# A change to a kernel

A Trainium2 kernel in raw Bass. Each change is traced through the code before it is run; then its result is given, and at the end why.

## The inputs

From the reference program:

~~~python
D_MODEL = 2048
BATCH = 1
SEQ = 512
DEPTH = 1
DEC_BATCH = 1
DEC_SEQ = 64
PAST_LEN = 128
CHUNK = 64
N_META = 16
HEAD_DIM = 64
MIX_WIDTH = D_MODEL
FOX_WIDTH = MIX_WIDTH // 2
SWA_WIDTH = MIX_WIDTH - FOX_WIDTH
N_FOX_HEADS = FOX_WIDTH // HEAD_DIM
N_SWA_HEADS = SWA_WIDTH // HEAD_DIM
N_SWA_KV = N_SWA_HEADS // 4
SWA_GROUP = N_SWA_HEADS // N_SWA_KV
SWA_KV_WIDTH = N_SWA_KV * HEAD_DIM
WINDOW = 128
WINDOW_CHUNKS = WINDOW // CHUNK
N_BUCKETS = 32
MAX_DISTANCE = 128
Q_BLOCK = 128
ALPHA = (2 * DEPTH) ** 0.25
BETA = (8 * DEPTH) ** -0.25
LN_EPS = 1e-5
NEG = -1e30
SCALE = HEAD_DIM ** -0.5
SPLIT_SIZES = (FOX_WIDTH, FOX_WIDTH, FOX_WIDTH, FOX_WIDTH, N_FOX_HEADS,
               SWA_WIDTH, SWA_KV_WIDTH, SWA_KV_WIDTH, SWA_WIDTH)
IN_COLS = sum(SPLIT_SIZES)
kernel_name = "hybrid_fox_swa_streaming_step"
_drawn_inputs = setup_inputs
def setup_inputs(seed: int = 0) -> dict:
    key = jax.random.key(seed)
    ks = jax.random.split(key, 16)
    swa_len = min(WINDOW, PAST_LEN)
    f32 = jnp.float32
    return {
        "x_prompt": jax.random.normal(ks[0], (BATCH, SEQ, D_MODEL), f32),
        "x_sample": jax.random.normal(ks[1], (DEC_BATCH, DEC_SEQ, D_MODEL), f32),
        "cache_fox_k": jax.random.normal(ks[2], (DEPTH, DEC_BATCH, PAST_LEN, N_FOX_HEADS, HEAD_DIM), f32),
        "cache_fox_v": jax.random.normal(ks[3], (DEPTH, DEC_BATCH, PAST_LEN, N_FOX_HEADS, HEAD_DIM), f32),
        "cache_fox_logf": jax.nn.log_sigmoid(2.0 + jax.random.normal(ks[4], (DEPTH, DEC_BATCH, PAST_LEN, N_FOX_HEADS), f32)),
        "cache_swa_k": jax.random.normal(ks[5], (DEPTH, DEC_BATCH, swa_len, N_SWA_KV, HEAD_DIM), f32),
        "cache_swa_v": jax.random.normal(ks[6], (DEPTH, DEC_BATCH, swa_len, N_SWA_KV, HEAD_DIM), f32),
        "meta_tokens": jax.random.normal(ks[7], (N_META, D_MODEL), f32),
        "w_in": jax.random.normal(ks[8], (DEPTH, D_MODEL, IN_COLS), f32) * D_MODEL ** -0.5,
        "b_forget": 2.0 + 0.5 * jax.random.normal(ks[9], (DEPTH, N_FOX_HEADS), f32),
        "swa_sinks": 0.5 * jax.random.normal(ks[10], (DEPTH, N_SWA_HEADS), f32),
        "rel_bias": 0.1 * jax.random.normal(ks[11], (N_BUCKETS, N_SWA_HEADS), f32),
        "w_out": jax.random.normal(ks[12], (DEPTH, MIX_WIDTH, D_MODEL), f32) * (MIX_WIDTH ** -0.5 * BETA),
        "ln_g": 1.0 + 0.05 * jax.random.normal(ks[13], (DEPTH, D_MODEL), f32),
        "ln_b": 0.02 * jax.random.normal(ks[14], (DEPTH, D_MODEL), f32),
    }
def setup_inputs(seed=0):
    import zlib
    import numpy as np
    out = dict(_drawn_inputs(seed))
    spreads = {}
    factors = {'cache_fox_k': 4.382,
     'cache_fox_v': 3.027,
     'cache_fox_logf': 8.0,
     'swa_sinks': 52.661,
     'rel_bias': 24.237,
     'ln_b': 2.793}
    for name, (base, spread) in spreads.items():
        noise = np.random.default_rng([zlib.crc32(name.encode()), seed]).standard_normal(out[name].shape)
        drawn = base * np.exp(spread * noise) if base else spread * noise
        out[name] = __import__('jax').numpy.asarray(drawn.astype(out[name].dtype))
    for name, factor in factors.items():
        out[name] = (out[name] * factor).astype(out[name].dtype)
    return out
~~~

## The kernel

This version passes the check below. Parts that the changes do not touch are left out, as marked.

~~~python
# ... lines 1 to 5 stand in the diff
F32 = mybir.dt.float32
F32R = mybir.dt.float32r
ALU = mybir.AluOpType
ACT = mybir.ActivationFunctionType
AX = mybir.AxisListType.X
P = 128
D_MODEL = 2048
SEQ, DEC_SEQ, PAST, N_META = 512, 64, 128, 16
HD, CHUNK = 64, 64
N_HEADS = 16
WINDOW = 128
N_BUCKETS, MAX_DISTANCE = 32, 128
SCALE = HD ** -0.5
ALPHA = 2.0 ** 0.25
LN_EPS = 1e-5
NEG = -1e30
KO = D_MODEL // P
TOK = N_META + SEQ + DEC_SEQ
NQ = SEQ + DEC_SEQ
# ... lines 25 to 30 stand in the diff
PROJ_TILES = 4 * FOX_PAIRS + 2 * 2 + 2 * SWA_PAIRS
NT = D_MODEL // 512
# ... lines 33 to 39 left out
SLOTS = 4
# ... lines 41 to 47 left out
UNITS = [(index, head) for index in range(5) for head in range(2)]
QTILE = [3, 2, 1, 0, 4]
V_NEW, V_CACHE = 5, 6
# ... lines 51 to 63 left out
class Fox:
# ... lines 65 to 69 left out
    def first(u):
        return 2 * u if u < 2 else u + 2
    @staticmethod
    def keys(tile):
        return N_META + P * (tile + 1) if tile < 4 else PAST + DEC_SEQ
    @staticmethod
    def score_pieces(tile):
        return [(0, 272), (272, 528)] if tile == 3 else [(0, Fox.keys(tile))]
# ... lines 78 to 86 stand in the diff
        return [(P * j, P) for j in range(4)], [(P * 4, N_META), (NEW, DEC_SEQ)]
    @staticmethod
    def value_copies():
        return (P, 0, 2, 0, 0), (P, 2, 2, 0, 2), (N_META, 4, 1, 1, 0), (DEC_SEQ, V_NEW, 1, 1, 1)
class Swa:
# ... lines 92 to 96 left out
    def first(u):
        return u
    @staticmethod
    def keys(tile):
        return {0: N_META + P, 4: PAST + DEC_SEQ}.get(tile, 2 * P)
    @staticmethod
    def score_pieces(tile):
        return [(0, Swa.keys(tile))]
# ... lines 105 to 114 stand in the diff
    @staticmethod
    def value_copies():
        return (N_META, 0, 1, 0, 0), (P, 1, 3, 0, 1), (P, 4, 1, 1, 0), (DEC_SEQ, V_NEW, 1, 1, 1)
class Stretch:
    def __init__(self, tiles, n0, own=None, pair=None, kv=None, kind=None, g=None, kvs=None,
                 turn_before=None, keep=False, first=False, final=False):
        self.tiles, self.n0, self.own, self.pair, self.kv = tiles, n0, own, pair, kv
        self.kind, self.g, self.kvs = kind, g, kvs
        self.turn_before, self.keep, self.first, self.final = turn_before, keep, first, final
# ... lines 124 to 141 left out
    def at(self, plan, s):
        return [u for u in range(10) if self.kind and plan[u] == s]
    def bank(self, k, h):
        return 2 + h if self.first and k == 1 else h
    def score_bank(self, p):
        return 5 if self.final else 2 + p % 2
    def turn_bank(self, p):
        return 6 if self.final else 4 + p % 2
    def value_bank(self, u):
        return 7 if self.final else 6 + u % 2
    def heads_bank(self, part):
        return (6 if self.final else 4) + part
def build(nc, xT, w_all, w_ff, b_f, lf_cache, k_cache, v_cache, sinks, rel, keep_k, keep_v,
          x_p, x_s, ln_g, ln_b, y_p, y_s, fkT, fvT, lf_out, skT, svT, kept_k, kept_v):
    ctx = ExitStack()
    with ctx:
        place = [(nc.sbuf_base + 63) // 64 * 64]
        def sb(name, shape, dt, at=None):
            size = int(np.prod(shape[1:])) * 4
            if at is None:
                at = place[0]
                place[0] += (size + 31) // 32 * 32
            return nc.alloc_sbuf_tensor_at(name, shape, dt, offset=at)
        def sem(name):
            return ctx.enter_context(nc.semaphore(name))
# ... lines 167 to 170 left out
        LOW = SEQ + 2 * DEC_SEQ
# ... lines 172 to 176 left out
        x_raw = sb("x_raw", [P, KO, TOK], F32)
        mixT = sb("mixT", [P, KO, TOK], F32, at=stage_at)
        rows = sb("rows", [P, MT, D_MODEL], F32, at=stage_at)
        attention_at = place[0] = stage_at + MT * D_MODEL * 4
# ... lines 181 to 205 stand in the diff
        neg_max, total, recip = small[:, 0:5], small[:, 8:13], small[:, 16:21]
        sink_exp, sink_pair, neg_sink = small[:, 24:29], small[:, 32:34], small[:, 34:36]
        wff_parts = sb("wff_parts", [P, KO, 3, N_HEADS], F32R, at=cbc_at + TOK * 4)
        wff = o_nat[:, 0:2, :].rearrange("p a (b c) -> p (a b) c", c=N_HEADS)
        bias_rows, relT, lfc = pt[0:16, 0, 0:3, :], pt[0:16, 1, 0, 0:32], pt[0:16, 1, 1, :]
# ... lines 211 to 214 left out
        cT = sb("cT", [N_HEADS, C_LEN], F32, at=gates_at + 5 * TOK * 4)
        ones = cbc[0:16, 0, 0:TOK]
        lfT = kT[0:16, :]
# ... lines 218 to 227 left out
        ps = ctx.enter_context(nc.psum_tensor("ps", [P, 8, 512], F32))
# ... lines 229 to 234 left out
        wff_high, wff_low = sem("wff_high"), sem("wff_low")
        w_half_loaded = [sem(f"w_half_loaded{i}") for i in range(4)]
        w_loaded = [sem("w_loaded0"), sem("w_loaded1")]
        x_high, x_low = sem("x_high"), sem("x_low")
        w_high, w_low = sem("w_high"), sem("w_low")
        projected = [sem("projected0"), sem("projected1")]
        evacuated = [sem("evacuated0"), sem("evacuated1")]
        gates_joined = sem("gates_joined")
        gates_summed, gate_step, gate_exp = sem("gates_summed"), sem("gate_step"), sem("gate_exp")
        c_ready, c_stored, cq_turned, cq_ready = (sem(n) for n in ("c_ready", "c_stored", "cq_turned", "cq_ready"))
# ... lines 245 to 250 stand in the diff
        kc_high, kc_split = sem("kc_high"), sem("kc_split")
        k_stored, v_stored, kept_stored = sem("k_stored"), sem("v_stored"), sem("kept_stored")
        pair_terms = sem("pair_terms")
        silu_tanh = sem("silu_tanh")
        scored, score_read, masked, max_ready = sem("scored"), sem("score_read"), sem("masked"), sem("max_ready")
        max_raw, exp_done, sink_done, total_done, recip_done = (
            sem(n) for n in ("max_raw", "exp_done", "sink_done", "total_done", "recip_done"))
        turned, turned_read = sem("turned"), sem("turned_read")
        valued, value_read = sem("valued"), sem("value_read")
        heads_turned, gated = sem("heads_turned"), sem("gated")
        v_turned, v_ready = sem("v_turned"), sem("v_ready")
        mix_high, mix_low = sem("mix_high"), sem("mix_low")
        rows_loaded, norm_loaded = sem("rows_loaded"), sem("norm_loaded")
        out_tile_done = sem("out_tile_done")
        out_summed, residual, stat_done = sem("out_summed"), sem("residual"), sem("stat_done")
        moments_ready, root_ready, rstd_ready, eps_ready, centred, normed = (
# ... lines 267 to 273 stand in the diff
                run(Stretch("vgqk", 4 * g, own=Fox, pair=g, kv=g, kind=Fox, g=g - 1, kvs=g))
            for m in range(2):
# ... lines 276 to 292 left out
        def head_rows(head):
            return slice(HD * head, HD * head + HD)
# ... lines 295 to 313 left out
        def _(sp):
            sp.dma_start(wff, w_ff).then_inc(wff_loaded, 16)
            for what, i in opening:
                if what == "x":
                    sp.dma_start(x_raw[:, x_part(i), :], xT[:, x_part(i), :]).then_inc(x_loaded[i], 16)
                else:
                    slot, a = w_part(i)
# ... lines 321 to 347 left out
        def _(pool):
            pool.dma_start(kept_k, keep_k).then_inc(kept_stored, 16)
            pool.dma_start(kept_v, keep_v).then_inc(kept_stored, 16)
# ... lines 351 to 364 stand in the diff
            pool.dma_start(c_rows, cT[:]).then_inc(c_stored, 16)
            pool.dma_start(lf_out, lfT).then_inc(lf_stored, 16)
            pool.wait_ge(c_stored, 16)
            pool.wait_ge(bias_stored, 16)
            def load_bias(g):
                for i, (a, b, lo, hi) in enumerate(((0, CHUNK, 0, 3 * CHUNK), (CHUNK, P, CHUNK, 2 * P))):
                    base = rel_copies[bass.ds(2 * g - 2 * FOX_PAIRS, 2), a, P - 1 - a + lo:P - a + lo]
                    src = bass.AP(tensor=base.tensor, offset=base.offset,
                                  ap=[[REL - 1, b - a], [P * REL, 2], [1, hi - lo]])
                    pool.dma_start(bias[a:b, :, lo:hi], src).then_inc(row_terms_loaded, 16)
            def run(st):
# ... lines 376 to 381 left out
                if kv is not None:
                    for h in range(2):
                        pool.wait_ge(evacuated[h], st.n0 + 1)
                    row = (kv if st.own is Fox else kv - FOX_PAIRS) * P
# ... lines 386 to 388 left out
                if st.own is Fox:
                    pool.wait_ge(c_stored, 16)
                    if before:
                        pool.wait_ge(score_read, Fox.base(g))
                    pool.sem_inc(pool_passed, 1)
                    for head in range(2):
                        pool.dma_start(cbc[:, head, :], c_rows[bass.ds(2 * g + head, 1), :]
                                       .rearrange("a n -> (a n)").partition_broadcast(P)
                                       ).then_inc(row_terms_loaded, 16)
# ... lines 398 to 403 stand in the diff
                        pool.wait_ge(scored, st.kind.base(st.g) + st.kind.PIECES)
                    pool.sem_inc(pool_passed, 1)
                    pool.dma_start(kc[:], k_cache[bass.ds(kv, 1)].rearrange("a p n -> p (a n)")
# ... lines 407 to 409 left out
                    pool.sem_inc(pool_passed, 1)
# ... lines 411 to 419 left out
            for m in range(MT):
# ... lines 421 to 423 left out
                src = x_p[m * P:(m + 1) * P, :] if m < 4 else x_s
# ... lines 425 to 428 left out
        def _(act):
# ... lines 430 to 438 left out
            def evacuate(st, k, h):
                tile, n = st.tiles[k], st.n0 + k
                act.wait_ge(projected[h], n + 1)
                first, width = span(tile, h)
                src = ps[:, st.bank(k, h), 0:width]
                if tile == "g":
                    if h == 1:
                        act.wait_ge(evacuated[0], n + 1)
                    nc.scalar.activation(g_tmp[:], src, ACT.Tanh, scale=0.5).then_inc(silu_tanh, 1)
# ... lines 448 to 455 stand in the diff
                    if h == 0 and st.kind is not None:
                        act.wait_ge(stored, 16 * st.kv)
                    if h == 0 and st.first and tile == "k":
                        act.wait_ge(lf_stored, 16)
                    if tile == "k":
                        for head in range(2):
                            for to in (head_rows(0), head_rows(1)):
                                nc.scalar.activation(k2[to, head, first:first + width],
                                                     ps[head_rows(head), st.bank(k, h), 0:width], ACT.Copy)
                    nc.scalar.activation(dst[:, first:first + width], src, ACT.Copy).then_inc(evacuated[h], 1)
            def cached_high(st):
# ... lines 467 to 512 stand in the diff
                    if what == "x":
                        act.wait_ge(x_loaded[i], 16)
                        nc.scalar.activation(xh[:, x_part(i), :], x_raw[:, x_part(i), :], ACT.Copy
                                             ).then_inc(x_high, 1)
                    else:
                        slot, a = w_part(i)
                        act.wait_ge(w_half_loaded[i], 16)
                        nc.scalar.activation(wh[slot][:, a], w_raw[slot][:, a], ACT.Copy).then_inc(w_high, 1)
# ... lines 521 to 583 left out
            for i, m in enumerate(last_order):
# ... lines 585 to 589 left out
                nc.scalar.activation(rstd[r, 0, m:m + 1], moments[r, m, 1:2], ACT.Sqrt,
                                     bias=eps[r, :]).then_inc(root_ready, 1)
        @block.vector
        def _(dve):
# ... lines 594 to 598 left out
            def silu(st, k, h):
                dve.wait_ge(silu_tanh, 2 * st.pair + h + 1)
                nc.vector.scalar_tensor_tensor(out=at_pair(st.pair, h * (NQ // 2), NQ // 2), in0=g_tmp[:],
                                               scalar=1.0, in1=ps[:, st.bank(k, h), 0:NQ // 2], op0=ALU.add,
                                               op1=ALU.mult).then_inc(evacuated[h], 1)
            def low_parts(st, k, h):
                first, width = span(st.tiles[k], h)
                if st.tiles[k] == "q":
                    first -= N_META
# ... lines 608 to 626 stand in the diff
            def read_out(st, k, h):
                if st.tiles[k] == "g":
                    silu(st, k, h)
                elif st.tiles[k] in "qk":
                    low_parts(st, k, h)
# ... lines 632 to 639 stand in the diff
                    nc.vector.tensor_scalar(neg_sink, src, -1.0, None, ALU.mult).then_inc(pair_terms, 1)
                dve.wait_ge(pair_terms, 2 * st.g + 2)
            def scores(st, u):
# ... lines 643 to 649 stand in the diff
                    dve.wait_ge(turned, st.kind.base(st.g) + st.kind.first(u - SLOTS + 1))
                if u == 0:
                    dve.wait_ge(row_terms_loaded, 32 * st.g + 32)
# ... lines 653 to 692 stand in the diff
                for i, (first, width) in enumerate(((0, SEQ), (SEQ, DEC_SEQ))):
                    dve.wait_ge(heads_turned, 2 * g + i + 1)
                    m = at_pair(g, first, width)
                    nc.vector.scalar_tensor_tensor(out=m, in0=ps[:, st.heads_bank(i), 0:width], scalar=0.5, in1=m,
                                                   op0=ALU.mult, op1=ALU.mult).then_inc(gated, 1)
            def keep_values(st):
                for rows_, b0, n, bank, j in st.own.value_copies():
                    dve.wait_ge(v_turned, 2 * st.kv + bank + 1)
# ... lines 701 to 703 left out
            def bias_table():
                for a, b, bucket in bias_runs():
                    ins = nc.vector.tensor_copy(bias_rows[:, a:b],
                                                relT[:, bucket:bucket + 1].broadcast_to([16, b - a]))
# ... lines 708 to 713 stand in the diff
                for what, i in opening:
                    if what == "x":
                        dve.wait_ge(x_high, i + 1)
                        nc.vector.tensor_tensor(xl[:, x_part(i), :], x_raw[:, x_part(i), :],
                                                xh[:, x_part(i), :].bitcast(F32), ALU.subtract).then_inc(x_low, 1)
                    else:
                        slot, a = w_part(i)
# ... lines 721 to 746 left out
            def gate_sums():
                dve.wait_ge(gate_step, 5)
                dve.wait_ge(gate_exp, 2)
                nc.vector.scalar_tensor_tensor(out=wk, in0=az, scalar=1e-30, in1=wk, op0=ALU.max,
                                               op1=ALU.mult).then_inc(gate_step, 1)
                dve.wait_ge(gate_step, 6)
                nc.vector.scalar_tensor_tensor(out=wk, in0=wk, scalar=1.0, in1=e, op0=ALU.min,
                                               op1=ALU.mult).then_inc(gate_step, 1)
                dve.wait_ge(gate_step, 7)
                nc.vector.scalar_tensor_tensor(out=lfT, in0=z, scalar=0.0, in1=wk, op0=ALU.min,
                                               op1=ALU.subtract).then_inc(gate_step, 1)
# ... lines 758 to 765 stand in the diff
                    nc.vector.tensor_tensor_scan(out, ones[:, 0:n], src, start, ALU.mult,
                                                 ALU.add).then_inc(c_ready, 1)
            def keep_gates():
# ... lines 769 to 771 left out
                nc.vector.tensor_copy(cq[0:DEC_SEQ, 4, :], ps[0:DEC_SEQ, O_BANK, 64:80]).then_inc(cq_ready, 1)
# ... lines 773 to 779 left out
            def run(st):
# ... lines 781 to 786 left out
                for s in range(st.begin, st.end + 1):
# ... lines 788 to 805 left out
                        gate_heads(st, st.g)
                    if s == st.v_at:
# ... lines 808 to 814 stand in the diff
                            mixed_low(ko)
            whole(dve, run)
# ... lines 817 to 819 left out
            def add_residual(nt, i, m, bank):
                dve.wait_ge(out_summed, MT * nt + i + 1)
                row = at_column_tile(m, nt)
                if m == MT - 1:
                    dve.wait_ge(sample_joined, nt + 1)
                    high = sample_high[P - DEC_SEQ:, :]
# ... lines 826 to 878 left out
        def _(pe):
# ... lines 880 to 886 left out
            def products(st, k, h, chunks):
                first, width = span(st.tiles[k], h)
# ... lines 889 to 896 left out
            def opening_products(st):
# ... lines 898 to 900 left out
                    return range(x_part(i).start, KO if i == X_PARTS - 3 else x_part(i).stop)
                pe.wait_ge(wff_low, 1)
# ... lines 903 to 909 stand in the diff
                        for h in range(2):
                            half = slice(h * (TOK // 2), (h + 1) * (TOK // 2))
# ... lines 912 to 923 left out
                    products(st, 1, h, range(x_part(X_PARTS - 2).start, KO))
            def turn_gates():
# ... lines 926 to 968 stand in the diff
                    if st.kind is Swa:
                        pe.wait_ge(gated, 2 * st.g)
                for i, piece in enumerate(st.kind.blocks(tile)):
# ... lines 972 to 987 stand in the diff
                    pe.wait_ge(v_cached, 16 * st.kvs)
# ... lines 989 to 1002 stand in the diff
                if g is st.turn_before:
                    pe.wait_ge(v_ready, 4 * st.kvs)
                for index in (3, 2, 1, 0):
# ... lines 1006 to 1013 stand in the diff
                if st.kind:
                    pe.wait_ge(gated, 2 * st.g + (0 if st.keep else 2))
                for bank, blocks in enumerate(st.own.value_blocks()):
# ... lines 1017 to 1020 left out
            def out_group(tile, slot, ko, m, bank):
# ... lines 1022 to 1026 left out
                else:
                    high, low = (mix_parts[:, ko, a:a + P] for a in (m * P, LOW + m * P))
# ... lines 1029 to 1097 left out
def head_columns():
    fox = list(range(N_HEADS))
    group = N_HEADS // 4
    swa = [8 * m + group * e + p for m in range(2) for p in range(4) for e in range(2)]
    return fox, swa
def kernel(x_prompt, x_sample, cache_fox_k, cache_fox_v, cache_fox_logf, cache_swa_k, cache_swa_v,
# ... lines 1104 to 1107 left out
    width = N_HEADS * HD
# ... lines 1109 to 1111 left out
    def columns(first, heads):
        return np.concatenate([np.arange(first + HD * h, first + HD * h + HD) for h in heads])
    order = []
    for g in range(FOX_PAIRS):
        order += [columns(c, fox[2 * g:2 * g + 2]) for c in (fv, fg, fq, fk)]
    for m in range(2):
        for p in range(4):
            pair = swa[2 * (4 * m + p):2 * (4 * m + p) + 2]
            gates_queries = [columns(c, pair) for c in (sg, sq)]
            if p == 0:
                values, keys = (columns(c, (2 * m, 2 * m + 1)) for c in (sv, sk))
# ... lines 1123 to 1160 left out
    ins, args = {}, {}
# ... lines 1162 to 1183 left out
~~~

## The check

Each version is built for the chip and then run in the instruction-level simulator with its race detector on. The run must end, and the outputs must be finite and agree with the reference within bounds. A version can fail by a data race, a semaphore race, a deadlock, NaN or inf, wrong values, a read of memory that it has not written, or a refusal by the build. The simulator fills memory that was never written with NaN and refuses most reads of bytes that still belong to an earlier tile.

## Change 1, to the kernel above

~~~diff
--- before.py
+++ after.py
@@ -1,5 +1,4 @@
 from contextlib import ExitStack
-from itertools import groupby
 import numpy as np
 import concourse.bass as bass
 from concourse import mybir
@@ -25,6 +24,7 @@
 NEW = N_META + SEQ
 C_LEN = NEW + PAST + DEC_SEQ
 C_SAMPLE = NEW
+KEYS = NEW + DEC_SEQ + PAST
 FOX_PAIRS = SWA_PAIRS = N_HEADS // 2
 PAIRS = FOX_PAIRS + SWA_PAIRS
 KV_SETS = FOX_PAIRS + 2
@@ -78,9 +78,9 @@
     @staticmethod
     def blocks(tile):
         if tile == 4:
-            return [[(0, PAST, V_CACHE, 0), (PAST, DEC_SEQ, V_NEW, 0)]]
-        each = [(P * j, P, j, 0) for j in range(tile + 1)]
-        each += [(P * (tile + 1), N_META, tile + 1, P - 32 if tile else 0)]
+            return [[(0, P, V_NEW), (DEC_SEQ, P, V_CACHE)]]
+        each = [(P * j, P, j) for j in range(tile + 1)]
+        each += [(P * (tile + 1), N_META, tile + 1)]
         return [each[:4], each[4:]] if tile == 3 else [each]
     @staticmethod
     def value_blocks():
@@ -105,10 +105,15 @@
     @staticmethod
     def blocks(tile):
         if tile == 4:
-            return [[(0, PAST, V_CACHE, 0), (PAST, DEC_SEQ, V_NEW, 0)]]
+            return [[(0, P, V_NEW), (DEC_SEQ, P, V_CACHE)]]
         if tile == 0:
-            return [[(0, N_META, 0, 0), (N_META, P, 1, 0)]]
-        return [[(0, P, tile, 0), (P, P, tile + 1, 0)]]
+            return [[(N_META, P, 1), (0, N_META, 0)]]
+        return [[(0, P, tile), (P, P, tile + 1)]]
+    @staticmethod
+    def bias_parts(tile):
+        if tile == 4:
+            return [(0, DEC_SEQ, PAST), (DEC_SEQ, PAST, 0)]
+        return [(0, Swa.keys(tile), 2 * P - Swa.keys(tile))]
     @staticmethod
     def value_blocks():
         return ([(0, N_META)] + [(N_META + P * j, P) for j in range(3)], [(N_META + 3 * P, P), (NEW, DEC_SEQ)])
@@ -181,25 +186,24 @@
         cqp = sb("cqp", [P, 5, 2], F32)
         kT = sb("kT", [P, TOK], F32)
         vT = sb("vT", [P, TOK], F32)
-        q2 = sb("q2", [P, 2, NQ], F32R)
-        k2 = sb("k2", [P, 2, TOK], F32R)
-        kc2 = sb("kc2", [P, 2, PAST], F32R)
-        kc_low = sb("kc_low", [P, PAST], F32R)
+        q2 = sb("q2", [P, 2 * NQ + DEC_SEQ], F32R)
+        k2 = sb("k2", [P, 2, KEYS], F32R)
+        k_low = sb("k_low", [P, 2, KEYS], F32R)
         spare_at = stage_at + KO * TOK * 4
-        k_low = sb("k_low", [P, TOK], F32R, at=spare_at)
-        kc = sb("kc", [P, PAST], F32, at=spare_at + TOK * 4)
+        kc = sb("kc", [P, PAST], F32, at=spare_at)
+        pt_meta = sb("pt_meta", [P, 2, P], F32, at=spare_at + 512)
+        g_tmp = sb("g_tmp", [P, NQ // 2], F32, at=spare_at + 1536)
+        cq = sb("cq", [P, 5, N_HEADS], F32, at=spare_at + 2688)
+        sink = sb("sink", [P, N_HEADS], F32, at=spare_at + 3008)
         v_nat = sb("v_nat", [P, 7, P], F32)
         tb = sb("tb", [P, SLOTS, N_META + SEQ], F32)
-        pt = sb("pt", [P, 2, 5, P], F32)
+        pt = sb("pt", [P, 2, 4, P], F32)
         cbc_at = place[0]
         cbc = sb("cbc", [P, 2, C_LEN], F32)
-        bias = sb("bias", [P, 2, 2 * P], F32)
+        bias = sb("bias", [P, 2, 2 * P], F32, at=cbc_at)
         o_nat = sb("o_nat", [P, 5, P], F32)
-        g_tmp = sb("g_tmp", [P, NQ // 2], F32)
-        cq = sb("cq", [P, 5, N_HEADS], F32)
         ident = sb("ident", [P, P], F32)
         causal = sb("causal", [P, P], F32)
-        sink = sb("sink", [P, N_HEADS], F32)
         small = sb("small", [P, 64], F32)
         bf = sb("bf", [N_HEADS, 1], F32)
         assert place[0] <= nc.sbuf_usable_end, place[0]
@@ -245,6 +249,7 @@
         lf_stored = sem("lf_stored")
         bias_made, bias_stored, bias_copied = sem("bias_made"), sem("bias_stored"), sem("bias_copied")
         constants, ones_made = sem("constants"), sem("ones_made")
+        zeros, bias_masked = sem("zeros"), sem("bias_masked")
         row_terms_loaded = sem("row_terms_loaded")
         k_cached, v_cached = sem("k_cached"), sem("v_cached")
         q_high, k_split = sem("q_high"), sem("k_split")
@@ -267,7 +272,7 @@
             sem(n) for n in ("moments_ready", "root_ready", "rstd_ready", "eps_ready", "centred", "normed"))
         sample_joined, sample_added = sem("sample_joined"), sem("sample_added")
         y_stored = sem("y_stored")
-        pool_passed, pe_passed = sem("pool_passed"), sem("pe_passed")
+        pool_passed = sem("pool_passed")
         def whole(engine, run):
             run(Stretch("vgqk", 0, own=Fox, pair=0, kv=0, first=True))
             with engine.Fori(1, FOX_PAIRS) as g:
@@ -351,14 +356,20 @@
             nc.gpsimd.memset(ident[:], 0.0).then_inc(constants, 1)
             nc.gpsimd.memset(causal[:], 0.0).then_inc(constants, 1)
             pool.wait_ge(constants, 2)
-            nc.gpsimd.memset(bias[0:CHUNK, :, 3 * CHUNK:], NEG).then_inc(constants, 1)
-            pool.wait_ge(constants, 3)
-            nc.gpsimd.memset(bias[CHUNK:P, :, 0:CHUNK], NEG).then_inc(constants, 1)
-            pool.wait_ge(constants, 4)
             nc.gpsimd.affine_select(out=ident[:], in_=ident[:], compare_op=ALU.not_equal, fill=1.0, base=0,
                                     pattern=[[-1, P]], channel_multiplier=1).then_inc(constants, 1)
             nc.gpsimd.affine_select(out=causal[:], in_=causal[:], compare_op=ALU.is_ge, fill=NEG, base=0,
                                     pattern=[[-1, P]], channel_multiplier=1).then_inc(constants, 1)
+            nc.gpsimd.memset(q2[:, 2 * NQ:].bitcast(F32), 0.0).then_inc(zeros, 1)
+            nc.gpsimd.memset(pt_meta[:], 0.0).then_inc(zeros, 1)
+            nc.gpsimd.memset(v_nat[:, 4:6, :], 0.0).then_inc(zeros, 1)
+            nc.gpsimd.memset(cq[:], 0.0).then_inc(zeros, 1)
+            pool.wait_ge(constants, 4)
+            pool.wait_ge(zeros, 4)
+            nc.gpsimd.memset(k_low[HD:P, 0, :].bitcast(F32), 0.0).then_inc(zeros, 1)
+            pool.wait_ge(zeros, 5)
+            nc.gpsimd.memset(k_low[0:HD, 1, :].bitcast(F32), 0.0).then_inc(zeros, 1)
+            pool.wait_ge(zeros, 6)
             pool.wait_ge(bias_made, 1)
             pool.dma_start(rel_rows, bias_rows).then_inc(bias_stored, 16)
             pool.wait_ge(c_ready, 3)
@@ -398,6 +409,11 @@
                 if st.own is Swa:
                     pool.wait_ge(score_read, Swa.base(g))
                     pool.sem_inc(pool_passed, 1)
+                    if st.kind is Fox:
+                        nc.gpsimd.memset(bias[0:CHUNK, :, 3 * CHUNK:], NEG).then_inc(bias_masked, 1)
+                        pool.wait_ge(bias_masked, 1)
+                        nc.gpsimd.memset(bias[CHUNK:P, :, 0:CHUNK], NEG).then_inc(bias_masked, 1)
+                        pool.wait_ge(bias_masked, 2)
                     load_bias(g)
                 if kv is not None:
                     if before:
@@ -448,8 +464,9 @@
                 elif tile == "q":
                     for head in range(2):
                         r = head_rows(head)
-                        ins = nc.scalar.activation(q2[r, head, first - N_META:first - N_META + width],
-                                                   ps[r, st.bank(k, h), 0:width], ACT.Copy, scale=SCALE)
+                        at = head * NQ + first - N_META
+                        ins = nc.scalar.activation(q2[r, at:at + width], ps[r, st.bank(k, h), 0:width], ACT.Copy,
+                                                   scale=SCALE)
                     ins.then_inc(q_high, 1)
                 else:
                     dst, stored = (kT, k_stored) if tile == "k" else (vT, v_stored)
@@ -467,46 +484,44 @@
                 act.wait_ge(k_cached, 16 * st.kv + 16)
                 for head in range(2):
                     for to in (head_rows(0), head_rows(1)):
-                        ins = nc.scalar.activation(kc2[to, head, :], kc[head_rows(head), :], ACT.Copy)
+                        ins = nc.scalar.activation(k2[to, head, TOK:], kc[head_rows(head), :], ACT.Copy)
                 ins.then_inc(kc_high, 1)
             def probabilities(st, u):
                 index, head = UNITS[u]
                 tile, slot, n = QTILE[index], u % 5, 10 * st.g + u + 1
-                q = P if tile < 4 else DEC_SEQ
                 act.wait_ge(max_ready, n)
-                t = tb[0:q, u % SLOTS, 0:st.kind.keys(tile)]
-                nc.scalar.activation(t, t, ACT.Exp, bias=neg_max[0:q, slot:slot + 1],
-                                     accum_out=total[0:q, slot:slot + 1]).then_inc(exp_done, 1)
+                t = tb[:, u % SLOTS, 0:st.kind.keys(tile)]
+                nc.scalar.activation(t, t, ACT.Exp, bias=neg_max[:, slot:slot + 1],
+                                     accum_out=total[:, slot:slot + 1]).then_inc(exp_done, 1)
                 if st.kind is Swa:
-                    nc.scalar.activation(sink_exp[0:q, slot:slot + 1], sink_pair[0:q, head:head + 1], ACT.Exp,
-                                         bias=neg_max[0:q, slot:slot + 1]).then_inc(sink_done, 1)
+                    nc.scalar.activation(sink_exp[:, slot:slot + 1], sink_pair[:, head:head + 1], ACT.Exp,
+                                         bias=neg_max[:, slot:slot + 1]).then_inc(sink_done, 1)
             def keep_turned(st, u):
                 tile = QTILE[UNITS[u][0]]
-                q = P if tile < 4 else DEC_SEQ
                 if u >= 2:
                     act.wait_ge(valued, 10 * st.g + u - 1)
-                b = 0
                 for i, piece in enumerate(st.kind.blocks(tile)):
                     p = st.kind.first(u) + i
                     act.wait_ge(turned, st.kind.base(st.g) + p + 1)
                     bank = st.turn_bank(p)
-                    for (w, q0), group in groupby(enumerate(piece), key=lambda x: (x[1][1], x[1][3])):
-                        j = [x[0] for x in group]
-                        src = ps[0:w, bank, j[0] * P:(j[-1] + 1) * P].rearrange("p (b q) -> p b q", q=P)
-                        ins = nc.scalar.activation(pt[0:w, u % 2, b + j[0]:b + j[-1] + 1, q0:q], src[:, :, q0:q],
-                                                   ACT.Copy)
+                    full = sum(w == P for _, w, _ in piece)
+                    if full:
+                        src = ps[:, bank, 0:full * P].rearrange("p (b q) -> p b q", q=P)
+                        ins = nc.scalar.activation(pt[:, u % 2, 0:full, :], src, ACT.Copy)
+                    if full < len(piece):
+                        ins = nc.scalar.activation(pt_meta[0:N_META, u % 2, :],
+                                                   ps[0:N_META, bank, full * P:(full + 1) * P], ACT.Copy)
                     ins.then_inc(turned_read, 1)
-                    b += len(piece)
             def normalize(st, u):
                 index, head = UNITS[u]
                 slot, n = u % 5, 10 * st.g + u + 1
-                q = P if QTILE[index] < 4 else DEC_SEQ
                 act.wait_ge(valued, n)
                 act.wait_ge(recip_done, n)
-                nc.scalar.activation(o_nat[0:q, index, HD * head:HD * head + HD], ps[0:q, st.value_bank(u), 0:HD],
-                                     ACT.Copy, scale=recip[0:q, slot:slot + 1]).then_inc(value_read, 1)
+                nc.scalar.activation(o_nat[:, index, HD * head:HD * head + HD], ps[:, st.value_bank(u), 0:HD],
+                                     ACT.Copy, scale=recip[:, slot:slot + 1]).then_inc(value_read, 1)
             def opening_splits(st):
                 act.wait_ge(wff_loaded, 16)
+                act.wait_ge(zeros, 6)
                 nc.scalar.activation(wff_parts[:, :, 0, :], wff, ACT.Copy).then_inc(wff_high, 1)
                 nc.scalar.activation(wff_parts[:, :, 1, :], wff, ACT.Copy).then_inc(wff_high, 1)
                 for what, i in opening:
@@ -608,19 +623,19 @@
                     dve.wait_ge(q_high, 2 * st.pair + h + 1)
                     for head in range(2):
                         r, other = head_rows(head), head_rows(1 - head)
+                        at = slice(head * NQ + first, head * NQ + first + width)
                         ins = nc.vector.scalar_tensor_tensor(
-                            out=q2[other, head, first:first + width], in0=ps[r, st.bank(k, h), 0:width],
-                            scalar=SCALE, in1=q2[r, head, first:first + width].bitcast(F32), op0=ALU.mult,
-                            op1=ALU.subtract)
+                            out=q2[other, at], in0=ps[r, st.bank(k, h), 0:width], scalar=SCALE,
+                            in1=q2[r, at].bitcast(F32), op0=ALU.mult, op1=ALU.subtract)
                     ins.then_inc(evacuated[h], 1)
                 else:
                     dve.wait_ge(evacuated[h], st.n0 + k + 1)
-                    keys_low(k_low, kT, k2, slice(first, first + width)).then_inc(k_split, 1)
-            def keys_low(out, keys, high, columns):
+                    keys_low(kT[:, first:first + width], slice(first, first + width)).then_inc(k_split, 1)
+            def keys_low(keys, columns):
                 for head in range(2):
                     r = head_rows(head)
-                    ins = nc.vector.tensor_tensor(out[r, columns], keys[r, columns],
-                                                  high[r, head, columns].bitcast(F32), ALU.subtract)
+                    ins = nc.vector.tensor_tensor(k_low[r, head, columns], keys[r, :],
+                                                  k2[r, head, columns].bitcast(F32), ALU.subtract)
                 return ins
             def at_pair(g, first, width):
                 return mixT[:, bass.ds(g, 1), first:first + width].rearrange("p a n -> p (a n)")
@@ -632,8 +647,7 @@
             def pair_constants(st):
                 if st.kind is Fox:
                     nc.vector.tensor_copy(cqp[:, 0:4, :], cq[:, 0:4, bass.ds(2 * st.g, 2)]).then_inc(pair_terms, 1)
-                    nc.vector.tensor_copy(cqp[0:DEC_SEQ, 4, :], cq[0:DEC_SEQ, 4, bass.ds(2 * st.g, 2)]
-                                          ).then_inc(pair_terms, 1)
+                    nc.vector.tensor_copy(cqp[:, 4, :], cq[:, 4, bass.ds(2 * st.g, 2)]).then_inc(pair_terms, 1)
                 else:
                     src = sink[:, bass.ds(2 * st.g - 2 * FOX_PAIRS, 2)]
                     nc.vector.tensor_copy(sink_pair, src).then_inc(pair_terms, 1)
@@ -643,7 +657,6 @@
                 index, head = UNITS[u]
                 tile, slot, n = QTILE[index], u % 5, 10 * st.g + u + 1
                 row = tb[:, u % SLOTS, :]
-                q = P if tile < 4 else DEC_SEQ
                 keys = st.kind.keys(tile)
                 base = st.kind.base(st.g) + st.kind.first(u)
                 if u >= SLOTS:
@@ -653,40 +666,39 @@
                 pieces = st.kind.score_pieces(tile)
                 for i, (a, b) in enumerate(pieces):
                     dve.wait_ge(scored, base + i + 1)
-                    src = ps[0:q, st.score_bank(st.kind.first(u) + i), 0:b - a]
-                    dst = row[0:q, a:b]
+                    bank = st.score_bank(st.kind.first(u) + i)
                     if st.kind is Fox:
                         c0 = a + (C_SAMPLE if tile == 4 else 0)
                         ins = nc.vector.scalar_tensor_tensor(
-                            out=dst, in0=src, scalar=cqp[0:q, index, head:head + 1],
-                            in1=cbc[0:q, head, c0:c0 + b - a], op0=ALU.add, op1=ALU.subtract)
+                            out=row[:, a:b], in0=ps[:, bank, 0:b - a], scalar=cqp[:, index, head:head + 1],
+                            in1=cbc[:, head, c0:c0 + b - a], op0=ALU.add, op1=ALU.subtract)
                     else:
-                        c0 = 2 * P - keys if tile == 0 else 0
-                        ins = nc.vector.tensor_tensor(dst, src, bias[0:q, head, c0:c0 + keys], ALU.add)
+                        for to, n_keys, c0 in st.kind.bias_parts(tile):
+                            ins = nc.vector.tensor_tensor(row[:, to:to + n_keys], ps[:, bank, to:to + n_keys],
+                                                          bias[:, head, c0:c0 + n_keys], ALU.add)
                     ins.then_inc(score_read, 1)
                 dve.wait_ge(score_read, base + len(pieces))
                 if st.kind is Fox:
-                    own = row[0:q, keys - q:keys]
-                    nc.vector.tensor_tensor(own, own, causal[0:q, 0:q], ALU.add).then_inc(masked, 1)
+                    own = row[:, keys - P:keys] if tile < 4 else row[:, 0:DEC_SEQ]
+                    nc.vector.tensor_tensor(own, own, causal[:, 0:P if tile < 4 else DEC_SEQ], ALU.add
+                                            ).then_inc(masked, 1)
                     dve.wait_ge(masked, n)
-                    nc.vector.tensor_reduce(neg_max[0:q, slot:slot + 1], row[0:q, 0:keys], AX, ALU.max,
+                    nc.vector.tensor_reduce(neg_max[:, slot:slot + 1], row[:, 0:keys], AX, ALU.max,
                                             negate=True).then_inc(max_ready, 1)
                 else:
-                    nm = neg_max[0:q, slot:slot + 1]
-                    nc.vector.tensor_reduce(nm, row[0:q, 0:keys], AX, ALU.max,
-                                            negate=True).then_inc(max_raw, 1)
+                    nm = neg_max[:, slot:slot + 1]
+                    nc.vector.tensor_reduce(nm, row[:, 0:keys], AX, ALU.max, negate=True).then_inc(max_raw, 1)
                     dve.wait_ge(max_raw, n - 10 * FOX_PAIRS)
-                    nc.vector.tensor_tensor(nm, nm, neg_sink[0:q, head:head + 1], ALU.min).then_inc(max_ready, 1)
+                    nc.vector.tensor_tensor(nm, nm, neg_sink[:, head:head + 1], ALU.min).then_inc(max_ready, 1)
             def reciprocals(st, u):
                 slot, n = u % 5, 10 * st.g + u + 1
-                q = P if QTILE[UNITS[u][0]] < 4 else DEC_SEQ
-                t, rc = total[0:q, slot:slot + 1], recip[0:q, slot:slot + 1]
+                t, rc = total[:, slot:slot + 1], recip[:, slot:slot + 1]
                 if u >= 5:
                     dve.wait_ge(value_read, n - 5)
                 dve.wait_ge(exp_done, n)
                 if st.kind is Swa:
                     dve.wait_ge(sink_done, n - 10 * FOX_PAIRS)
-                    nc.vector.tensor_tensor(t, t, sink_exp[0:q, slot:slot + 1], ALU.add).then_inc(total_done, 1)
+                    nc.vector.tensor_tensor(t, t, sink_exp[:, slot:slot + 1], ALU.add).then_inc(total_done, 1)
                     dve.wait_ge(total_done, n - 10 * FOX_PAIRS)
                 nc.vector.reciprocal(rc, t).then_inc(recip_done, 1)
             def gate_heads(st, g):
@@ -708,6 +720,7 @@
                 ins.then_inc(bias_made, 1)
             def opening_splits(st):
                 nc.vector.memset(ones, 1.0).then_inc(ones_made, 1)
+                dve.wait_ge(zeros, 6)
                 dve.wait_ge(wff_high, 2)
                 nc.vector.tensor_tensor(wff_parts[:, :, 2, :], wff, wff_parts[:, :, 0, :].bitcast(F32),
                                         ALU.subtract).then_inc(wff_low, 1)
@@ -758,8 +771,8 @@
                 dve.wait_ge(gate_step, 8)
                 dve.wait_ge(ones_made, 1)
                 for i, (out, src, start) in enumerate((
-                        (cT[:, 0:NEW], lfT[:, 0:NEW], 0.0), (cT[:, NEW:NEW + PAST], lfc, 0.0),
-                        (cT[:, NEW + PAST:], lfT[:, NEW:], cT[:, NEW + PAST - 1:NEW + PAST]))):
+                        (cT[:, 0:NEW], lfT[:, 0:NEW], 0.0), (cT[:, TOK:], lfc, 0.0),
+                        (cT[:, NEW:TOK], lfT[:, NEW:], cT[:, C_LEN - 1:]))):
                     if i == 2:
                         dve.wait_ge(c_ready, 2)
                     n = out.shape[1]
@@ -808,7 +821,7 @@
                         keep_values(st)
                     if st.kv is not None and s == CACHED_AT:
                         dve.wait_ge(kc_high, st.kv + 1)
-                        keys_low(kc_low, kc, kc2, slice(0, PAST)).then_inc(kc_split, 1)
+                        keys_low(kc[:], slice(TOK, KEYS)).then_inc(kc_split, 1)
                     if st.final:
                         out_split(weights_low, s)
                         for ko in mixed_at(s):
@@ -903,7 +916,8 @@
                 for i in range(X_PARTS):
                     pe.wait_ge(x_low, i + 1 if i < X_PARTS - 3 else X_PARTS)
                     if i == X_PARTS - 1:
-                        pe.wait_ge(constants, 6)
+                        pe.wait_ge(constants, 4)
+                        pe.wait_ge(zeros, 6)
                     chunks = range(x_part(i).start, x_part(i).stop)
                     for ko in ahead(i):
                         w = wff_parts[:, ko, :, :].rearrange("p a b -> p (a b)")
@@ -926,43 +940,36 @@
                 pe.wait_ge(c_ready, 3)
                 for index in range(5):
                     tile = QTILE[index]
-                    first, q = (N_META + P * tile, P) if tile < 4 else (NEW + PAST, DEC_SEQ)
+                    first, q = (N_META + P * tile, P) if tile < 4 else (NEW, DEC_SEQ)
                     ins = nc.tensor.transpose(ps[0:q, O_BANK, 16 * index:16 * index + 16], cT[:, first:first + q],
                                               ident[0:16, 0:16])
                 ins.then_inc(cq_turned, 1)
             def score(st, u):
                 index, head = UNITS[u]
-                tile, r = QTILE[index], slice(HD * head, HD * head + HD)
-                q = P if tile < 4 else DEC_SEQ
+                tile = QTILE[index]
                 if u == 0:
                     for h in range(2):
                         pe.wait_ge(evacuated[h], st.n0)
                     pe.wait_ge(k_split, 2 * st.kvs)
                 if tile == 4 and head == 0:
                     pe.wait_ge(kc_split, st.kvs)
-                queries = slice(P * tile, P * tile + q)
+                queries = q2[:, head * NQ + P * tile:head * NQ + P * (tile + 1)]
                 if tile == 4:
-                    pieces = [[(kc2, kc_low, 0, PAST, 0), (k2, k_low, NEW, TOK, PAST)]]
+                    pieces = [(NEW, KEYS)]
                 elif st.kind is Swa and tile:
-                    first = N_META + P * (tile - 1)
-                    pieces = [[(k2, k_low, first, first + 2 * P, 0)]]
+                    pieces = [(N_META + P * (tile - 1), N_META + P * (tile + 1))]
                 else:
-                    pieces = [[(k2, k_low, a, b, 0)] for a, b in st.kind.score_pieces(tile)]
-                for i, piece in enumerate(pieces):
+                    pieces = st.kind.score_pieces(tile)
+                for i, (a, b) in enumerate(pieces):
                     p = st.kind.first(u) + i
                     if p >= st.depth:
                         pe.wait_ge(score_read, st.kind.base(st.g) + p - st.depth + 1)
-                        if tile == 4:
-                            pe.sem_inc(pe_passed, 1)
-                    for high, low, a, b, at in piece:
-                        out = ps[0:q, st.score_bank(p), at:at + b - a]
-                        nc.tensor.matmul(out, q2[:, head, queries], high[:, head, a:b], start=True, stop=False)
-                        ins = nc.tensor.matmul(out, q2[r, head, queries], low[r, a:b], start=False, stop=True)
-                    ins.then_inc(scored, 1)
+                    out = ps[:, st.score_bank(p), 0:b - a]
+                    nc.tensor.matmul(out, queries, k2[:, head, a:b], start=True, stop=False)
+                    nc.tensor.matmul(out, queries, k_low[:, head, a:b], start=False, stop=True).then_inc(scored, 1)
             def turn(st, u):
                 index, head = UNITS[u]
                 tile = QTILE[index]
-                q = P if tile < 4 else DEC_SEQ
                 pe.wait_ge(exp_done, 10 * st.g + u + 1)
                 if u == 0:
                     pe.wait_ge(v_ready, 4 * st.kvs)
@@ -972,16 +979,13 @@
                     p = st.kind.first(u) + i
                     if p >= st.depth:
                         pe.wait_ge(turned_read, st.kind.base(st.g) + p - st.depth + 1)
-                    if tile == 4 or piece[0][3]:
-                        pe.sem_inc(pe_passed, 1)
-                    for j, (first, w, _, q0) in enumerate(piece):
-                        ins = nc.tensor.transpose(ps[0:w, st.turn_bank(p), j * P + q0:j * P + q],
-                                                  tb[q0:q, u % SLOTS, first:first + w], ident[q0:q, q0:q])
+                    for j, (first, w, _) in enumerate(piece):
+                        ins = nc.tensor.transpose(ps[0:w, st.turn_bank(p), j * P:(j + 1) * P],
+                                                  tb[:, u % SLOTS, first:first + w], ident[:])
                     ins.then_inc(turned, 1)
             def values(st, u):
                 index, head = UNITS[u]
                 tile = QTILE[index]
-                q = P if tile < 4 else DEC_SEQ
                 blocks = [x for piece in st.kind.blocks(tile) for x in piece]
                 pieces = len(st.kind.blocks(tile))
                 if tile == 4 and head == 0:
@@ -989,14 +993,11 @@
                 if u >= st.depth:
                     pe.wait_ge(value_read, 10 * st.g + u - st.depth + 1)
                 pe.wait_ge(turned_read, st.kind.base(st.g) + st.kind.first(u) + pieces)
-                order = list(range(len(blocks)))
-                if blocks[-1][3]:
-                    order[-2:] = reversed(order[-2:])
-                for i, j in enumerate(order):
-                    _, w, block_, q0 = blocks[j]
-                    ins = nc.tensor.matmul(ps[q0:q, st.value_bank(u), 0:HD], pt[0:w, u % 2, j, q0:q],
-                                           v_nat[0:w, block_, HD * head:HD * head + HD],
-                                           start=(i == 0), stop=(i == len(order) - 1))
+                for j, (_, w, block_) in enumerate(blocks):
+                    weights = pt[:, u % 2, j, :] if w == P else pt_meta[:, u % 2, :]
+                    ins = nc.tensor.matmul(ps[:, st.value_bank(u), 0:HD], weights,
+                                           v_nat[:, block_, HD * head:HD * head + HD],
+                                           start=(j == 0), stop=(j == len(blocks) - 1))
                 ins.then_inc(valued, 1)
             def turn_heads(st, g):
                 pe.wait_ge(value_read, 10 * g + 10)
@@ -1006,8 +1007,7 @@
                     tile = QTILE[index]
                     ins = nc.tensor.transpose(ps[:, st.heads_bank(0), tile * P:(tile + 1) * P], o_nat[:, index, :], ident[:])
                 ins.then_inc(heads_turned, 1)
-                nc.tensor.transpose(ps[:, st.heads_bank(1), 0:DEC_SEQ], o_nat[0:DEC_SEQ, 4, :],
-                                    ident[0:DEC_SEQ, 0:DEC_SEQ]).then_inc(heads_turned, 1)
+                nc.tensor.transpose(ps[:, st.heads_bank(1), 0:P], o_nat[:, 4, :], ident[:]).then_inc(heads_turned, 1)
             def turn_values(st):
                 for h in range(2):
                     pe.wait_ge(evacuated[h], st.n0 + 1)
~~~

### Trace

1. Hunks in order.
 - `groupby` import dropped.
 - `KEYS = NEW + DEC_SEQ + PAST` added.
 - `blocks` for Fox and Swa reordered (sample tile: new keys first); `bias_parts` added.
 - SBUF: `q2` flattened with a 64-column tail, `k2`/`k_low` become `[P, 2, KEYS]`, `kc2`/`kc_low` go, `pt_meta` is added in the spare area, `g_tmp`/`cq`/`sink` move there, `pt` has 4 blocks, `bias` aliases `cbc`.
 - Semaphores `zeros`, `bias_masked` added, `pe_passed` removed.
 - Pool: bias memsets moved, six zero memsets added, `constants` reaches 4.
 - ACT: q, cached keys, exp, turned copies, normalize on 128 rows.
 - DVE: `low_parts`, `keys_low`, `scores`, `reciprocals`, scans.
 - PE: opening waits, gate turning, `score`, `turn`, `values`, `turn_heads`.

2. Spare layout. `spare_at = stage_at + 16*592*4 = stage_at + 37888`; `attention_at = stage_at + 5*8192 = stage_at + 40960`, so 3072 bytes. `kc` 0 to 512, `pt_meta` 512 to 1536, `g_tmp` 1536 to 2688, `cq` 2688 to 3008, `sink` 3008 to 3072. Exact fit, no overlap with `x_raw` or `mixT`. It lies under `rows[:, 4, 1280:]`. Is that row loaded while `pt_meta` is live? The same `rows` slot starts at byte 32768 and covers `mixT` up to chunk 15, whose data exist only after the last gating, which follows the last `valued`. A load ordered after the reads of `mixT` is ordered after `pt_meta`. The load's own waits are left out.

3. Space. Old q2+k2+kc2+kc_low = 4608+4736+1024+512 = 10880; new 4864+5760+5760 = 16384, so +5504. `pt` -1024, `bias` -2048, `g_tmp` -1152, `cq` -320, `sink` -64: net +896 bytes. The total cannot be formed from the printed lines.

4. `bias` over `cbc`. `bias` is 2048 bytes, `cbc` 5760. Can Pool overwrite Fox terms still being read? Pool does `pool.wait_ge(score_read, Swa.base(g))` first; for the first Swa-owned stretch that is the count of all Fox pieces, provided `g` is 8. The opening aliases (`ones`, `wff_parts`) are long dead. `if st.kind is Fox` under `st.own is Swa` holds only for that stretch. The memsets cover `[0:64, :, 192:256]` and `[64:128, :, 0:64]`; `load_bias` writes columns 0:192 and 64:256 of the respective halves, disjoint. DVE reads after `row_terms_loaded` 32*8+32, from DMAs issued after `bias_masked` 2. Closed; later pairs keep the masks.

5. Opening zeros. `zeros` counts 4, then 5, then 6, each wait reachable. The first four memsets touch separate tensors. ACT and DVE both wait `zeros` 6 in `opening_splits`, PE before its last x part. `constants` is now 2 memsets plus 2 selects = 4, matching Pool and PE. No printed wait asks for 6. `cq` rows 0:64 of index 4 are written by DVE after that wait, rows 64:128 stay zero. Where `gates_at` lies is left out. Its definition is untouched, and the gates need 11840+2880 = 14720 bytes, which the 8448-byte `tb` cannot hold, so nothing printed places them over the zeroed buffers.

6. `pt` with 4 blocks: `bias_rows` uses `pt[.., 0, 0:3]`, `relT` and `lfc` use `[1, 0]` and `[1, 1]`. All fit.

7. Queries. Head 0 is at 0:576, head 1 at 576:1152, tail 1152:1216 zero. Tile 4 head 0 reads 512:640: 64 sample queries, then the first 64 queries of head 1, written. Head 1 reads 1088:1216: sample, then zeros. Rows 64:128 are finite waste. New overlap: u=8 reads head 1's first columns. Can the next pair's q evacuation land earlier? Its guard is left out. Since u=9 also reads `q2`, a guard over the whole pair covers this; only a guard narrowed to u=7 for h=0 would not. Left as a residual.

8. Score algebra. Head 0: q high in rows 0:64, low in 64:128, `k2` high in both halves, giving (q_high+q_low)·k_high. The second matmul uses `k_low[:, 0]`, rows 64:128 zeroed by `k_low[HD:P, 0, :]`; head 1 mirrors this with `k_low[0:HD, 1, :]`. `keys_low` writes only `[r, head, columns]`, so the zeros survive. Correct.

9. F32R. The zero memsets go through `.bitcast(F32)`; zero has the same bits either way. Whether the builder demands a rounded producer is not printed, and the Trainium skill does not say. The operands stay 128 partitions, with at most 272 output columns, inside one bank.

10. Cached keys. ACT writes `k2[to, head, TOK:]` after `k_cached`. Pool starts that DMA only after `pool.wait_ge(scored, st.kind.base(st.g) + st.kind.PIECES)`, so all readers of the old tail are done. DVE writes the `k_low` tail after `kc_high`; PE waits `kc_split` at tile 4. Both column ranges, NEW:TOK and TOK:720, are written before the single 192-wide read.

11. Gate order. Scan 1 writes 0:528, scan 2 writes 592:720 (128), scan 3 writes 528:592 from start `cT[:, C_LEN - 1:]` after `c_ready` 2. Start is column 719, the last cached sum. `C_SAMPLE = 528` then gives new, cache, matching the keys. The query column for tile 4 is 528:592. Consistent.

12. Swa bias for tile 4: `(0, 64, 128)` and `(64, 128, 0)` match the new order, and rows 64:128 read loaded or NEG columns. Two DVE writes, increment on the second. Is the first complete at the reduce? The wait on `score_read` follows a later instruction of the same queue. The Trainium skill's PSUM page calls that queue strict FIFO, and its VectorE page states that one intervening DVE op or the semaphore removes the stale read; here both stand between. Closed.

13. Sample-tile softmax. The causal add on `row[:, 0:64]` with `causal[:, 0:64]` masks new keys properly and adds 0 below row 64. Row maxima are over written finite values, so totals are at least 1 for Fox, and Swa adds a bounded sink term. No inf or NaN.

14. Turned copies. Fox tile 3: piece 0 full=4 fills `pt[0:4]`; piece 1 full=0 copies slot 0 into `pt_meta`. Tile 1: full=2, meta from slot 2. Swa tile 0: full=1, meta from slot 1, since the block order is full first. Tile 4: full=2. `ins` is always bound. `b` is no longer needed, because only a first piece has full blocks.

15. Values. Meta weights have rows 16:128 zero from the memset, so `v_nat[:, block]` contributes only its first 16 rows; the other rows are finite values of that or an earlier set, block 4 zeroed. Tile 4: block 0 transposes columns 0:128, new 64 plus cache 64, against `V_NEW` rows 64:128, which are zero and never rewritten by `value_copies` (64 rows). Block 1 is columns 64:192 against `V_CACHE`. Each cached key counts once. `pt_meta[u % 2]` reuse waits `valued` for u-2.

16. PSUM. Score, value and turned banks are written on all partitions that are read; one start and one stop per group. `turn_heads` writes 128 columns of its second bank, 64 are read; `o_nat[:, 4]` is fully written. Removing `pe_passed` drops only increments; the real waits `score_read`, `turned_read` and `kc_split` stay.

17. Weighing. No fault follows from the printed lines. The riskiest new access is the 128-row use of partly filled operands at tile 4, closed by `pe.wait_ge(zeros, 6)` and the fixed zero halves. What remains is the unseen q guard, the 896 extra bytes and the F32R memset. The forecast is a pass.

Verdict before the run: it passes the check (chance of passing: 77 in 100).

### Result

The version passed the check.

## Why change 1 passed

A near version failed with a data race:

~~~text
RaceCondition: Serialization hazard (Pool instruction with Q7 core 4 writing SBUF partitions 64-79 then Pool instruction with Q7 core 0 writing SBUF partitions 64-79): the earlier instruction is Pool instruction #11 and engine Pool is only synchronized with Pool instructions through #8 when the current instruction issues; two Q7 cores both reading, or both writing, the same 16 SBUF partitions at the same time can corrupt data and hang the Pool engine (seen on trn2 hardware). Make the Pool engine wait for the earlier instruction's completion before it issues the current one.
Earlier instruction:
[cut]
~~~

From that version to this one:

~~~diff
--- before.py
+++ after.py
@@ -361,10 +361,14 @@
             nc.gpsimd.affine_select(out=causal[:], in_=causal[:], compare_op=ALU.is_ge, fill=NEG, base=0,
                                     pattern=[[-1, P]], channel_multiplier=1).then_inc(constants, 1)
-            nc.gpsimd.memset(k_low[HD:P, 0, :].bitcast(F32), 0.0).then_inc(zeros, 1)
-            nc.gpsimd.memset(k_low[0:HD, 1, :].bitcast(F32), 0.0).then_inc(zeros, 1)
             nc.gpsimd.memset(q2[:, 2 * NQ:].bitcast(F32), 0.0).then_inc(zeros, 1)
             nc.gpsimd.memset(pt_meta[:], 0.0).then_inc(zeros, 1)
             nc.gpsimd.memset(v_nat[:, 4:6, :], 0.0).then_inc(zeros, 1)
             nc.gpsimd.memset(cq[:], 0.0).then_inc(zeros, 1)
+            pool.wait_ge(constants, 4)
+            pool.wait_ge(zeros, 4)
+            nc.gpsimd.memset(k_low[HD:P, 0, :].bitcast(F32), 0.0).then_inc(zeros, 1)
+            pool.wait_ge(zeros, 5)
+            nc.gpsimd.memset(k_low[0:HD, 1, :].bitcast(F32), 0.0).then_inc(zeros, 1)
+            pool.wait_ge(zeros, 6)
             pool.wait_ge(bias_made, 1)
             pool.dma_start(rel_rows, bias_rows).then_inc(bias_stored, 16)
@@ -408,4 +412,5 @@
                     if st.kind is Fox:
                         nc.gpsimd.memset(bias[0:CHUNK, :, 3 * CHUNK:], NEG).then_inc(bias_masked, 1)
+                        pool.wait_ge(bias_masked, 1)
                         nc.gpsimd.memset(bias[CHUNK:P, :, 0:CHUNK], NEG).then_inc(bias_masked, 1)
                         pool.wait_ge(bias_masked, 2)
~~~

The change most easily breaks where a Pool memset starts at partition 64 behind a full-partition Pool instruction. Q7 cores are counted from the operand's start partition (settled fact). Core 4 therefore serves 64-79 of `causal[:]`, `q2`, `pt_meta` or `cq`, while core 0 serves 64-79 of `k_low[HD:P, 0, :]`. The rule that decides the case comes from the message: two cores must not both write the same 16 partitions at once, even in different tensors. The GPSIMD page adds that consecutive Pool instructions are no barrier between cores.

The near version issued the `k_low[HD:P, 0, :]` memset straight after the `affine_select` on `causal`, with no wait. Its message, core 4 then core 0 on 64-79, fits that. The current instruction is almost surely this memset. Pool instruction #11 is likely the `causal` select.

This version moves the memset behind `pool.wait_ge(constants, 4)` and `pool.wait_ge(zeros, 4)`, which cover both selects and all four full memsets. `pool.wait_ge(zeros, 5)` and `pool.wait_ge(zeros, 6)` then fence the two `k_low` halves from each other and from later Pool work. The `bias` halves are on disjoint partitions, and the message does not concern them.

On a chip. No chip run of this version is shown, and a pass in the simulator leaves that open.

The trace in hindsight. The forecast was right, but the Pool core hazard was not examined. Step 5 tested the memsets for "separate tensors" and reachable waits, but it never said what `constants` 4 and `zeros` 4 protect. Its counts are correct.

Step 9 is false: "at most 272 output columns". `Fox.keys(2)` is 16 + 128*3 = 400, taken in one piece. 400 fp32 columns take 1600 bytes, so the one-bank conclusion stands.

The other sums recount correctly: 3072, 896, 14720.

The pass settles, for the build and simulator, the space, the F32R memsets and the q guard. Steps 2, 3, 5 and 7 leaned on left-out lines.

To carry over. When a change adds a Pool compute instruction starting at a partition other than 0, map its cores from that start and check that a wait or an explicit drain of the Pool engine covers each earlier Pool instruction in which another core touches the same 16 partitions, both reading or both writing, even in another tensor.
